# A change to a kernel

A Trainium2 kernel in raw Bass. Each change is traced through the code before it is run; then its result is given, and at the end why.

## The inputs

From the reference program:

~~~python
D_MODEL = 1024
BATCH = 1
SEQ = 512
DEPTH = 1
MEM_LEN = 256
ATT_W = D_MODEL // 2
ATT_HD = 64
ATT_HEADS = ATT_W // ATT_HD
DILATED = ((128, 1), (512, 4), (2048, 16))
BLK = 128
ML_W = D_MODEL // 2
ML_HEADS = 4
ML_HD = ML_W // ML_HEADS
CHUNK = 128
CONV_K = 4
MIX_W = ATT_W + ML_W
SPLITS = [ATT_W, 2 * ATT_W, 3 * ATT_W, 3 * ATT_W + 2 * ML_W, 3 * ATT_W + 3 * ML_W, 3 * ATT_W + 4 * ML_W]
W_IN = 3 * ATT_W + 4 * ML_W + 2 * ML_HEADS
XA_HEADS = 4
XA_HD = D_MODEL // XA_HEADS
D_FF = ((8 * D_MODEL // 3 + 255) // 256) * 256
REL_BUCKETS = 32
REL_MAX_DIST = 2048
ALPHA = (2 * DEPTH) ** 0.25
BETA = (8 * DEPTH) ** -0.25
LN_EPS = 1e-5
NEG = -1e30
kernel_name = 'hymba_dilated_mlstm_macaron_deepnorm'
_drawn_inputs = setup_inputs
def setup_inputs(seed: int = 0) -> dict:
    key = jax.random.key(seed)
    ks = jax.random.split(key, 20)
    f32 = jnp.float32
    nrm = lambda k, shape, scale: jax.random.normal(k, shape, f32) * scale
    return {
        'x': nrm(ks[0], (BATCH, SEQ, D_MODEL), 1.0),
        'mem': nrm(ks[1], (BATCH, MEM_LEN, D_MODEL), 1.0),
        'rel_bias': nrm(ks[2], (REL_BUCKETS, ATT_HEADS), 0.1),
        'ln_g': 1.0 + nrm(ks[3], (DEPTH, 4, D_MODEL), 0.02),
        'ln_b': nrm(ks[4], (DEPTH, 4, D_MODEL), 0.02),
        'ffn_w_gate': nrm(ks[5], (DEPTH, 2, D_MODEL, D_FF), D_MODEL ** -0.5),
        'ffn_w_up': nrm(ks[6], (DEPTH, 2, D_MODEL, D_FF), D_MODEL ** -0.5),
        'ffn_w_down': nrm(ks[7], (DEPTH, 2, D_FF, D_MODEL), BETA * D_FF ** -0.5),
        'w_in': nrm(ks[8], (DEPTH, D_MODEL, W_IN), D_MODEL ** -0.5),
        'conv_w': nrm(ks[9], (DEPTH, CONV_K, 2 * ML_W), CONV_K ** -0.5),
        'conv_b': nrm(ks[10], (DEPTH, 2 * ML_W), 0.02),
        'ig_bias': nrm(ks[11], (DEPTH, ML_HEADS), 0.1),
        'fg_bias': jnp.linspace(3.0, 6.0, ML_HEADS, dtype=f32)[None] + nrm(ks[12], (DEPTH, ML_HEADS), 0.1),
        'ml_norm_g': 1.0 + nrm(ks[13], (DEPTH, ML_W), 0.02),
        'w_out': nrm(ks[14], (DEPTH, MIX_W, D_MODEL), BETA * MIX_W ** -0.5),
        'xq_w': nrm(ks[15], (DEPTH, D_MODEL, D_MODEL), D_MODEL ** -0.5),
        'xkv_w': nrm(ks[16], (DEPTH, D_MODEL, 2 * D_MODEL), D_MODEL ** -0.5),
        'xo_w': nrm(ks[17], (DEPTH, D_MODEL, D_MODEL), BETA * D_MODEL ** -0.5),
    }
def setup_inputs(seed=0):
    import zlib
    import numpy as np
    out = dict(_drawn_inputs(seed))
    spreads = {}
    factors = {'rel_bias': 8.0, 'conv_b': 8.0, 'ig_bias': 8.0, 'ml_norm_g': 8.0}
    for name, (base, spread) in spreads.items():
        noise = np.random.default_rng([zlib.crc32(name.encode()), seed]).standard_normal(out[name].shape)
        drawn = base * np.exp(spread * noise) if base else spread * noise
        out[name] = __import__('jax').numpy.asarray(drawn.astype(out[name].dtype))
    for name, factor in factors.items():
        out[name] = (out[name] * factor).astype(out[name].dtype)
    return out
~~~

## The kernel

This version passes the check below. Parts that the changes do not touch are left out, as marked.

~~~python
import math
from contextlib import ExitStack
import concourse.bass as bass
from concourse import mybir
F32 = mybir.dt.float32
F32R = mybir.dt.float32r
ALU = mybir.AluOpType
ACT = mybir.ActivationFunctionType
AXX = mybir.AxisListType.X
P = 128
LN_EPS = 1e-5
MAX_F32 = 3.4e38
ALPHA = 2 ** 0.25
RAW = 3
SPL = 6
# ... lines 16 to 20 left out
def lin(const, per, i):
    return const if i is None else const + i * per
class Steps:
    def __init__(self, eng, sem):
        self.eng, self.sem, self.base, self.k = eng, sem, 0, 0
# ... lines 26 to 37 left out
def macaron_layer(nc, x, mem_cols, ln_g, ln_b, units, gate_cols, ig_bias, fg_bias, ml_g,
                  bias_by_key, lnm, conv_cols, g_rows, out):
    S, D = x.shape[1], x.shape[2]
    KT = D // P
    NB = S // P
    MB = mem_cols.shape[2] // P
    FT = FFN_TILES
    AH = bias_by_key.shape[0]
    AW = D // 2
    HD = AW // AH
    PAIRS = AH // 2
# ... lines 49 to 56 left out
    assert (S, D, MB, MW // MH, KT, HD, CK) == (512, 1024, 2, P, 8, 64, 4)
    assert FT % 3 == 1 and (FT - TAIL) % SPL == 0 and SPL == 2 * RAW
    U_F1 = KT - 4
    U_VA = U_F1 + 3 * FT
    U_QK = U_VA + 4
    U_C0 = U_QK + 2 * PAIRS
    U_VM = U_C0 + 2
    U_C1 = U_VM + 4
    U_OM = U_C1 + 2
    U_C2 = U_OM + 4
    U_XK = U_C2 + 4
    U_WO = U_XK + KT
    U_XV = U_WO + KT
    U_XQ = U_XV + KT
    U_XO = U_XQ + KT
    U_F2 = U_XO + KT
# ... lines 73 to 79 stand in the diff
    U_CONV = [U_C0, U_C0 + 1, U_C1, U_C1 + 1, U_C2, U_C2 + 1, U_C2 + 2, U_C2 + 3]
    G_QK = NB
    G_C0 = G_QK + 2 * PAIRS
    G_VM = G_C0 + 2
    G_C1 = G_VM + NB
    G_OM = G_C1 + 2
    G_C2 = G_OM + NB
    G_CONV = [G_C0, G_C0 + 1, G_C1, G_C1 + 1, G_C2, G_C2 + 1, G_C2 + 2, G_C2 + 3]
    def evacuated(g):
        return g + 1 if g < G_QK else g + 1 - 2 * PAIRS
    ctx = ExitStack()
    with ctx:
        KB = 1024
        start = -(-nc.sbuf_base // 64) * 64
# ... lines 94 to 107 left out
        whi = [sb(f"whi{s}", [P, D], F32R) for s in range(SPL)]
        wlo = [sb(f"wlo{s}", [P, D], F32R) for s in range(SPL)]
        raw = [sb(f"raw{s}", [P, D]) for s in range(RAW)]
# ... lines 111 to 140 left out
        vs = [at(f"vs{j}", [P, AH, 2 * HD], (hs_at if j < 2 else ar_at) + 4 * j * KB, F32R) for j in range(NB)]
# ... lines 142 to 163 left out
        qs = [[at(f"qs{s}_{e}", [P, S], heads_at[s][e], F32R) for e in range(2)] for s in range(2)]
# ... lines 165 to 181 left out
        kml = at("kml", [P, KT, MB * P], ar + 48 * KB, F32R)
        xph = [at(f"xph{s}", [P, MB, S], ar + (56 + 4 * s) * KB, F32R) for s in range(2)]
        xpl = [at(f"xpl{s}", [P, MB, S], ar + (67 + 21 * s) * KB, F32R) for s in range(2)]
        xp = [at(f"xp{s}", [P, MB * P], ar + (64 + s) * KB) for s in range(3)]
        vmh = at("vmh", [P, MB, D], ar + 72 * KB, F32R)
        vml = at("vml", [P, MB, D], hs_at + 16 * KB, F32R)
        qxh = [at(f"qxh{s}", [P, S], ar + (80 + 2 * s) * KB, F32R) for s in range(4)]
        qxl = [at(f"qxl{s}", [P, S], ar + (40 + 2 * s) * KB, F32R) for s in range(4)]
        squares = [at(f"squares{n}", [P, D], ar + (64 if n < 2 else 32) * KB) for n in range(4)]
        centered = [at(f"centered{n}", [P, D], ar + (68 if n < 2 else 36) * KB) for n in range(4)]
        cursor[0] += 185 * KB // 2
        assert cursor[0] <= start + size, (cursor[0], start + size)
        ps = [ctx.enter_context(nc.psum_tensor(f"ps{b}", [P, 512], F32)) for b in range(8)]
        def sem(name):
# ... lines 196 to 203 stand in the diff
        gb_in = sem("gb_in")
        wb_ready = sem("wb_ready")
        row_out = sem("row_out")
        pool_ok = sem("pool_ok")
        pool_step = sem("pool_step")
        hi_done = sem("hi_done")
        lo_done = sem("lo_done")
        unit_used = sem("unit_used")
        hhi_done = sem("hhi_done")
        hlo_done = sem("hlo_done")
        wg_hi_done = sem("wg_hi_done")
        wg_done = sem("wg_done")
        eg_ready = sem("eg_ready")
        h_done = sem("h_done")
        grp_done = sem("grp_done")
        acc_done = sem("acc_done")
        mean_done = sem("mean_done")
        rstd_done = sem("rstd_done")
        ln_done = sem("ln_done")
        out_ready = sem("out_ready")
        xtr_done = sem("xtr_done")
        xhi_done = sem("xhi_done")
# ... lines 226 to 228 left out
        head_hi_done = sem("head_hi_done")
        head_lo_done = sem("head_lo_done")
# ... lines 231 to 262 left out
        st_done = sem("st_done")
# ... lines 264 to 285 left out
        a_step = sem("a_step")
        v_step = sem("v_step")
        def transposed(n):
            i = n % NB
            p = ps[2 + n % 2][:, 0:(i + 1) * P]
            return p if i < 2 else p.rearrange("p (j c) -> p j c", c=P)
        def prob_blocks(pa, pb, i):
            if i < 2:
                return pa[:, i * P:(2 * i + 1) * P]
            return pb[:, 0:i + 1, (i - 2) * P:(i - 1) * P]
        block = ctx.enter_context(nc.Block())
        @block.sync
        def _(sp):
            def load(c, i=None):
                if i is not None or c >= RAW:
# ... lines 301 to 309 stand in the diff
                    load(c, i)
            for b in range(NB):
                for h in range(2):
                    c = slice(h * 512, h * 512 + 512)
                    sp.wait_ge(out_ready, 2 * b + h + 1)
                    sp.dma_start(out[0, b * P:(b + 1) * P, c], xn[:, b, c]).then_inc(row_out, 16)
            sp.wait_ge(row_out, 16 * 2 * NB)
        @block.gpsimd
        def _(pool):
            nc.gpsimd.memset(ident[:, :], 0.0).then_inc(pool_step, 1)
            pool.wait_ge(pool_step, 1)
            nc.gpsimd.affine_select(out=ident[:, :], in_=ident[:, :], compare_op=ALU.not_equal, fill=1.0,
                                    base=0, pattern=[[-1, P]], channel_multiplier=1).then_inc(pool_ok, 1)
            nc.gpsimd.memset(wg[:, :, :].bitcast(F32), 0.0).then_inc(pool_ok, 1)
            pool.wait_ge(lo_done, KT - 2)
# ... lines 325 to 339 left out
            for s in range(2):
                for e in range(2):
                    other = slice(HD - e * HD, P - e * HD)
# ... lines 343 to 379 left out
        def _(pe):
            mm = nc.tensor.matmul
            def need(u, i=None):
                pe.wait_ge(lo_done, lin(u + 1, SPL, i))
# ... lines 384 to 387 left out
            def cols_part(u, dst, xh, xl, k0, k1, rows=slice(None), used=True):
                s = u % SPL
                for k in range(k0, k1):
                    last = three(dst, whi[s][:, k * P:(k + 1) * P], wlo[s][:, k * P:(k + 1) * P],
# ... lines 392 to 395 left out
                pe.wait_ge(ln_done, NB * (n - 1) + b + 1)
                for k in range(KT):
                    last = nc.tensor.transpose(ps[2 * b + k // 4][:, (k % 4) * P:(k % 4 + 1) * P],
                                               xn[:, b, k * P:(k + 1) * P], ident[:, :])
                last.then_inc(xtr_done, 1)
            def ffn_up(n):
                u0, xh, xl = U_FFN[n], xth[3 * n], xtl[3 * n]
                def tile(f, i=None):
                    bank = 2 * (f % 3)
                    if i is not None or n or f >= 3:
                        pe.wait_ge(h_done, lin(FT * n + f - 2, 3, i))
                    need(u0 + 2 * f, i)
                    cols_part(u0 + 2 * f, ps[bank][:, :], xh, xl, 0, KT)
                    need(u0 + 2 * f + 1, i)
                    cols_part(u0 + 2 * f + 1, ps[bank + 1][:, :], xh, xl, 0, KT)
# ... lines 411 to 419 stand in the diff
                        mm(ps[u][:, :], whi[0][:, cols[u]], xl[:, 0, :], start=False, stop=False)
                    need(0)
                    for u in range(4):
                        last = mm(ps[u][:, :], wlo[0][:, cols[u]], xh[:, 0, :], start=False, stop=False)
                    last.then_inc(unit_used, 1)
                    for k in range(1, KT):
                        need(k)
                        for u in range(4):
                            cols = slice(u * P, (u + 1) * P)
                            last = three(ps[u][:, :], whi[k % SPL][:, cols], wlo[k % SPL][:, cols],
                                         xh[:, k, :], xl[:, k, :], False, k == KT - 1)
                        last.then_inc(unit_used, 1)
                else:
                    pe.wait_ge(xlo_done, NB * 2 + 2)
# ... lines 434 to 449 left out
            def product(n, k, b, start, stop, halves=(0, 1)):
                u0, nk, h0 = DOWN[n]
                u, s = u0 + k, (h0 + k) % SPL
                for half in halves:
                    c = slice(half * 512, half * 512 + 512)
                    last = three(ps[2 * b + half][:, :], hhi[s][:, b * P:(b + 1) * P],
                                 hlo[s][:, b * P:(b + 1) * P], whi[u % SPL][:, c], wlo[u % SPL][:, c],
                                 start, stop)
                return last
            def need_both(n, k, i=None):
                need(DOWN[n][0] + k, i)
                pe.wait_ge(hlo_done, lin(DOWN[n][2] + k + 1, SPL, i))
# ... lines 462 to 468 left out
            def down(n, order, first):
# ... lines 470 to 488 left out
                for b in range(NB):
                    for half in range(2):
                        end = b == NB - 1 and half == 1
                        for k in range(nk - TAIL, nk):
                            if b == 0 and half == 0:
                                need_both(n, k)
                            last = product(n, k, b, False, k == nk - 1, (half,))
                            if end:
                                last.then_inc(unit_used, 1)
                        if not end:
# ... lines 499 to 501 left out
            def rows_block(u0, b, dst, xh, xl):
                for t in range(4):
# ... lines 504 to 506 left out
                    for kk in range(2):
                        k = 2 * t + kk
                        last = three(dst, xh[:, k, b * P:(b + 1) * P], xl[:, k, b * P:(b + 1) * P],
                                     whi[s][:, kk * 512:(kk + 1) * 512], wlo[s][:, kk * 512:(kk + 1) * 512],
# ... lines 511 to 533 left out
            def bank_free(g):
                p, t = divmod(g - 2 - G_QK, 2)
                if g < G_QK + 2:
                    pe.wait_ge(v_lo_done, NB)
                elif p < PAIRS:
                    pe.wait_ge(head_hi_done, 6 * p + (2, 6)[t])
                    pe.wait_ge(head_lo_done, 4 * p + (2, 4)[t])
# ... lines 541 to 547 left out
            project(U_QK, G_QK)
            project(U_QK + 1, G_QK + 1)
# ... lines 550 to 556 left out
            def logits(n):
                h, i = divmod(n, NB)
                p, e = divmod(h, 2)
                if i == 0:
                    pe.wait_ge(head_hi_done, 6 * p + 4 + 2 * e)
                    pe.wait_ge(head_lo_done, 4 * p + 3 + e)
# ... lines 563 to 569 left out
                q = qs[p % 2][e][:, i * P:w]
# ... lines 571 to 615 left out
            project(U_QK + 2, G_QK + 2, 0, 2 * LEAD)
            for n in range(NA):
# ... lines 618 to 621 left out
                if n + LEAD < NA:
                    project(U_QK + 2 + t, G_QK + 2 + t, 2 * k, 2 * k + 2)
                else:
                    rows_group(U_VM, G_VM, n + LEAD - NA)
            for b in range(LEAD, NB):
                attention(NA + b - LEAD)
                rows_group(U_VM, G_VM, b)
            attention(NA + 2)
            def kq(h, j):
                s = NB * h + j
                if j == 0:
                    pe.wait_ge(conv_out, 2 * h + 2)
                if s < 2:
                    pe.wait_ge(lg_done, NA)
                else:
                    pe.wait_ge(st_done, s - 1)
# ... lines 638 to 644 stand in the diff
                    pe.wait_ge(att_out, AH)
                else:
# ... lines 647 to 652 stand in the diff
                                  vx[:, j, h, :], start=j == 0, stop=j == i)
                last.then_inc(mpv_done, 1)
            def mem_key(t):
                if t == 0:
                    pe.wait_ge(pj_ev, evacuated(G_C2 + 3))
                elif t >= 2:
                    pe.wait_ge(xk_ev, t - 1)
                need(U_XK + t)
                for half in range(2):
                    if t == 0:
                        pe.wait_ge(mlo_done, half + 1)
                    cols_part(U_XK + t, ps[6 + t % 2][:, 0:MB * P], mth, mtl, 4 * half, 4 * half + 4)
            for h in range(MH):
                kq(h, 0)
# ... lines 667 to 669 left out
                elif h == 1:
                    project(U_C2, G_C2)
                elif h == 3:
# ... lines 673 to 678 left out
                elif h == 1:
                    project(U_C2 + 1, G_C2 + 1)
                elif h == 3:
# ... lines 682 to 686 left out
                elif h == 1:
                    project(U_C2 + 2, G_C2 + 2)
                    project(U_C2 + 3, G_C2 + 3)
                elif h == 2:
# ... lines 691 to 696 left out
            def first(b):
                if b == 3:
                    pe.wait_ge(xk_ev, KT)
                elif b == 0:
                    pe.wait_ge(st_done, NB * MH)
                elif b == 2:
# ... lines 703 to 708 left out
            for k in range(KT):
# ... lines 710 to 713 left out
                for b in range(MB):
                    for half in range(2):
                        c = slice(half * 512, half * 512 + 512)
                        last = three(ps[2 * b + half][:, :], mth[:, k, b * P:(b + 1) * P],
                                     mtl[:, k, b * P:(b + 1) * P], whi[u % SPL][:, c], wlo[u % SPL][:, c],
# ... lines 719 to 729 left out
            for n in range(NX + 4):
# ... lines 731 to 741 left out
                elif n == NX - NB:
# ... lines 743 to 776 left out
                elif n < NX:
# ... lines 778 to 782 left out
                elif n == NX:
                    pe.wait_ge(xe_done, NX)
                    open_block(2, 0, 0, 2)
                elif n == NX + 1:
# ... lines 787 to 791 left out
        def _(act):
            step = Steps(act, a_step)
            def fn(*a, **k):
                return nc.scalar.activation(*a, **k)
            def split(c, i=None):
                if c >= U_END:
                    return
                act.wait_ge(raw_in[c % RAW], lin(16 * (c // RAW + 1), 16 * SPL // RAW, i))
                if i is not None or c >= SPL:
                    act.wait_ge(unit_used, lin(c - SPL + 1, SPL, i))
                fn(whi[c % SPL][:, :], raw[c % RAW][:, :], ACT.Copy).then_inc(hi_done, 1)
            def split_act(n, k, src, i=None):
                u0, nk, h0 = DOWN[n]
                if i is not None or k >= SPL:
                    act.wait_ge(unit_used, lin(u0 + k - SPL + 1, SPL, i))
                fn(hhi[(h0 + k) % SPL][:, :], src, ACT.Copy).then_inc(hhi_done, 1)
            def x_hi(n, b):
                act.wait_ge(xtr_done, NB * (n - 1) + b + 1)
                for h in range(2):
                    fn(xth[n][:, 4 * h:4 * h + 4, b * P:(b + 1) * P],
                       ps[2 * b + h][:, :].rearrange("p (k c) -> p k c", k=4), ACT.Copy).then_inc(xhi_done, 1)
            def inv_std(n, b):
                act.wait_ge(mean_done, NB * n + b + 1)
                step.link(fn(squares[n][:, :], xn[:, b, :], ACT.Square, bias=nmean[:, b:b + 1],
                             accum_out=sqsum[:, b:b + 1]))
                step.link(fn(rstd[:, b:b + 1], sqsum[:, b:b + 1], ACT.Ln, scale=1.0 / D, bias=eps_col[:, 0:1]))
                fn(rstd[:, b:b + 1], rstd[:, b:b + 1], ACT.Exp, scale=-0.5).then_inc(rstd_done, 1)
# ... lines 819 to 822 left out
            def split_h(n, k, i=None):
                act.wait_ge(h_done, lin(FT * n + k + 1, SPL, i))
                split_act(3 * n, k, h_tile(n, k, i), i)
            def split_mt(n, k):
                if n == 1 and k < PAIRS:
                    act.wait_ge(att_out, 2 * k + 2)
                else:
                    act.wait_ge(mt_ev, k + 1 - PAIRS if n == 1 else MH + k + 1)
                split_act(n, k, mt[n][:, k * S:(k + 1) * S])
            def ffn_up(n):
                u0 = U_FFN[n]
                act.preload_act_table_set("exp_and_others")
                def tile(f, i=None):
                    split(u0 + 2 * f + AHEAD, i)
                    act.wait_ge(unit_used, lin(u0 + 2 * f + 1, SPL, i) if n or f >= 2 or i is not None else KT)
                    if i is not None or n or f >= 3:
                        act.wait_ge(h_done, lin(FT * n + f - 2, 3, i))
                    fn(eg[n][f % 3][:, :], ps[2 * (f % 3)][:, :], ACT.Tanh, scale=0.5).then_inc(eg_ready, 1)
# ... lines 841 to 843 left out
                if n == 0:
                    act.wait_ge(small_in, 16 * SMALL)
                    act.wait_ge(pool_ok, 2)
                    fn(wg[:, :, 0:GW], wg_raw[:, :, :], ACT.Copy).then_inc(wg_hi_done, 1)
# ... lines 848 to 870 left out
            def tail(n):
                ut = DOWN[n][0] + DOWN[n][1] - TAIL
                split(ut + AHEAD)
                inv_std(n, 0)
                split(ut + AHEAD + 1)
                inv_std(n, 1)
                if n < 3:
                    x_hi(n + 1, 0)
                inv_std(n, 2)
                if n < 3:
                    x_hi(n + 1, 1)
                split(ut + AHEAD + 2)
                split(ut + AHEAD + 3)
                inv_std(n, 3)
# ... lines 885 to 901 stand in the diff
            ffn_down(0)
            def evacuate(g, dst, ready, value, func=ACT.Copy, scale=1.0, bank=None):
                act.wait_ge(ready, value)
                src = ps[6 + g % 2 if bank is None else bank][:, :]
                if len(dst.shape) == 3:
                    src = src.rearrange("p (h c) -> p h c", h=dst.shape[1])
                fn(dst, src, func, scale=scale).then_inc(pj_ev, 1)
            def va_block(b):
                ready = (grp_done, b + 1) if b < 3 else (unit_used, U_VA + 4)
                evacuate(b, vs[b][:, :, 0:HD], *ready, bank=2 * b)
            split(U_VA + 4)
            va_block(0)
            split(U_VA + 5)
            va_block(1)
# ... lines 916 to 921 left out
            fn(r_f[:, :], ps[1][32:GW, :], ACT.Copy).then_inc(f_ready, 1)
            fn(r_e[:, :], ps[1][96:64 + GW, :], ACT.Copy).then_inc(f_ready, 1)
            fn(r_a[:, :], ps[1][64:64 + MH, :], ACT.Copy).then_inc(f_ready, 1)
            def half(e):
                return slice(e * HD, e * HD + HD)
            def q_hi(p):
                act.wait_ge(unit_used, U_QK + 2 * p + 1)
                for e in range(2):
                    fn(qs[p % 2][e][half(e), :], ps[6 + G_QK % 2][half(e), :], ACT.Copy, scale=HD ** -0.5)\
                        .then_inc(head_hi_done, 1)
            def k_hi(p, e):
                act.wait_ge(unit_used, U_QK + 2 * p + 2)
                for d in (e, 1 - e):
                    fn(kh[p % 2][e][half(d), :], ps[7 - G_QK % 2][half(e), :], ACT.Copy).then_inc(head_hi_done, 1)
# ... lines 936 to 939 left out
            def conv_tanh(t):
                act.wait_ge(conv_y, t + 1)
                fn(craw[t % 2][:, CK - 1:], cy[t % 2][:, :], ACT.Tanh, scale=0.5).then_inc(conv_tanh_done, 1)
# ... lines 943 to 945 left out
            step.link(fn(r_e[:, :], r_e[:, :], ACT.Exp, scale=-1.0))
            fn(r_e[:, :], r_e[:, :], ACT.Ln, bias=1.0).then_inc(flog_done, 1)
            k_hi(0, 0)
            k_hi(0, 1)
            act.preload_act_table_set("exp_and_others")
            def exp_min():
                act.wait_ge(gcol_ready, 1)
                act.wait_ge(acol_done, 1)
                fn(emin[:, :, :], ps[5][:, 16:32].rearrange("p (b c) -> p b c", b=NB), ACT.Exp)\
                    .then_inc(emin_done, 1)
            def probs(n):
                w = (n % NB + 1) * P
                act.wait_ge(lg_done, n + 1)
                fn(lg[n % 3][:, 0:w], lg[n % 3][:, 0:w], ACT.Exp, bias=nmax[:, n:n + 1], scale=-1.0,
                   accum_out=rsum[:, n:n + 1]).then_inc(p_done, 1)
            def p_hi(n):
# ... lines 962 to 965 left out
                fn(prob_blocks(pah, pbh, i), transposed(n), ACT.Copy).then_inc(p_hi_done, 1)
            def part_copy(h):
                t, e = divmod(h, 2)
                act.wait_ge(pv_done, 2 * h + 2)
                fn(mt[1][half(e), t * S:(t + 1) * S], ps[4 + h % 2][half(1 - e), :], ACT.Copy).then_inc(part_done, 1)
            def mt_copy(h):
                act.wait_ge(ot_done, h + 1)
                t = PAIRS + h
                fn(mt[1][:, t * S:(t + 1) * S], ps[3][:, :], ACT.Copy).then_inc(mt_ev, 1)
            for n in range(NA):
                if n >= 2:
                    p_hi(n - 2)
                if n % NB == 3 and n >= 7:
                    part_copy((n - 7) // NB)
# ... lines 980 to 987 stand in the diff
                    conv_tile(1)
                if n in ATT_SPLITS:
                    split(U_QK + 5 + ATT_SPLITS.index(n))
                probs(n)
                if n == 2:
                    exp_min()
            conv_tanh(0)
            def vm_block(b):
                ready = (grp_done, 3 + b + 1) if b < 3 else (unit_used, U_VM + 4)
                evacuate(G_VM + b, vx[:, b, :, 0:P], *ready)
            def om_block(b):
                ready = (grp_done, 6 + b + 1) if b < 3 else (unit_used, U_OM + 4)
                evacuate(G_OM + b, om[:, b, :], *ready, func=ACT.Tanh, scale=0.5)
            act.wait_ge(pool_ok, 3)
# ... lines 1002 to 1012 left out
            def weights(h, j):
# ... lines 1014 to 1018 left out
                if s >= 2:
                    act.wait_ge(st_done, s - 1)
                last = fn(ew[j % 2][:, 0:P], gdiag[:, s, :], ACT.Exp, scale=-1.0, bias=acol[:, j, h:h + 1])
                if j < NB - 1:
                    last = fn(ew[j % 2][:, P:S - j * P], gsp[:, h, (j + 1) * P:S], ACT.Exp, scale=-1.0,
                              bias=acol[:, j, h:h + 1])
                last.then_inc(e_done, 1)
            def head_std(h0, h1):
                act.wait_ge(hvar_done, h1)
                step.link(fn(hrs[:, h0:h1, :], hmv[:, h0:h1, :, 1], ACT.Ln, bias=eps_col[:, 0:1]))
                fn(hrs[:, h0:h1, :], hrs[:, h0:h1, :], ACT.Exp, scale=-0.5).then_inc(hr_done, 1)
            def mem_hi(b):
                act.wait_ge(mem_in, 16)
                fn(mth[:, 4 * b:4 * b + 4, :], memn[:, 4 * b:4 * b + 4, :], ACT.Copy).then_inc(mhi_done, 1)
            def key_tile(t):
                act.wait_ge(unit_used, U_XK + t + 1)
                fn(km[:, t, :], ps[6 + t % 2][:, 0:MB * P], ACT.Copy).then_inc(xk_ev, 1)
# ... lines 1036 to 1101 left out
            def key_hi(half):
                act.wait_ge(xk_ev, KT)
                act.wait_ge(ln_done, NB * 2)
                rows = slice(4 * half, 4 * half + 4)
                fn(kmh[:, rows, :], km[:, rows, :], ACT.Copy).then_inc(xk_hi_done, 1)
            for k in range(KT):
# ... lines 1108 to 1110 left out
                elif k >= 6:
                    key_hi(k - 6)
            act.wait_ge(unit_used, U_XV + KT)
            for b in range(MB):
                for h in range(2):
                    fn(vmh[:, b, h * 512:(h + 1) * 512], ps[2 * b + h][:, :], ACT.Copy).then_inc(xv_ev, 1)
            def query(t):
                act.wait_ge(unit_used, U_XQ + t + 1)
                fn(qxh[t % 4][:, :], ps[6 + t % 2][:, :], ACT.Copy, scale=XSCALE).then_inc(xq_ev, 1)
# ... lines 1120 to 1123 left out
            for n in range(NX + 5):
                if n % 2 == 0 and 2 <= n <= 12:
                    query(1 + n // 2)
                if 2 <= n < NX + 2:
# ... lines 1128 to 1131 left out
                    fn(xph[h % 2][:, :, i * P:(i + 1) * P],
                       ps[2 + n % 2][:, 0:MB * P].rearrange("p (b c) -> p b c", b=MB), ACT.Copy).then_inc(xt_ev, 1)
                if n < NX:
# ... lines 1135 to 1137 left out
                    fn(xp[n % 3][:, :], ps[n % 2][:, 0:MB * P], ACT.Exp, bias=nmax[:, n:n + 1],
# ... lines 1139 to 1141 left out
                if n >= 7 and (n - 7) % NB < 2:
                    h, c = divmod(n - 7, NB)
                    t = 2 * h + c
                    act.wait_ge(xo_ready, t + 1)
                    fn(mt[2][:, t * S:(t + 1) * S], ps[4 + c][:, :], ACT.Copy).then_inc(mt_ev, 1)
                if n in SPLIT_STEPS:
                    split_mt(2, SPLIT_STEPS.index(n))
            mt_down(2)
            x_hi(3, 3)
            ffn_up(1)
            ffn_down(1)
        @block.vector
        def _(dve):
            v = nc.vector
            step = Steps(dve, v_step)
            def split(c, i=None):
                if c >= U_END:
                    return
                dve.wait_ge(hi_done, lin(c + 1, SPL, i))
                v.tensor_tensor(wlo[c % SPL][:, :], raw[c % RAW][:, :], whi[c % SPL][:, :].bitcast(F32),
                                ALU.subtract).then_inc(lo_done, 1)
            def split_act(n, k, src, i=None):
                u0, nk, h0 = DOWN[n]
                s = (h0 + k) % SPL
                dve.wait_ge(hhi_done, lin(h0 + k + 1, SPL, i))
                v.tensor_tensor(hlo[s][:, :], src, hhi[s][:, :].bitcast(F32), ALU.subtract).then_inc(hlo_done, 1)
            def x_lo(n, b):
                for h in range(2):
                    dve.wait_ge(xhi_done, KT + 2 * (NB * (n - 1) + b) + h + 1)
                    blk = (slice(None), slice(4 * h, 4 * h + 4), slice(b * P, (b + 1) * P))
                    last = v.tensor_tensor(xtl[n][blk], ps[2 * b + h][:, :].rearrange("p (k c) -> p k c", k=4),
                                           xth[n][blk].bitcast(F32), ALU.subtract)
                last.then_inc(xlo_done, 1)
            def norm(n, b):
                for h in range(2):
                    if b < NB - 1 or h == 0:
# ... lines 1178 to 1182 left out
                    half = xn[:, b, h * 512:(h + 1) * 512]
                    step.inc(v.scalar_tensor_tensor(out=half, in0=half, scalar=ALPHA, in1=ps[2 * b + h][:, :],
                                                    op0=ALU.mult, op1=ALU.add, accum_out=xsum[:, b, h:h + 1]))
                dve.wait_ge(v_step, step.base + step.k)
                v.tensor_scalar(nmean[:, b:b + 1], xsum[:, b, 0:1], xsum[:, b, 1:2], -1.0 / D, ALU.add, ALU.mult)\
# ... lines 1188 to 1190 left out
                step.link(v.scalar_tensor_tensor(out=centered[n][:, :], in0=xn[:, b, :], scalar=nmean[:, b:b + 1],
                                                 in1=gb[:, 0, :], op0=ALU.add, op1=ALU.mult))
                dve.wait_ge(rstd_done, NB * n + b + 1)
                if n < 3:
                    v.scalar_tensor_tensor(out=xn[:, b, :], in0=centered[n][:, :], scalar=rstd[:, b:b + 1],
                                           in1=gb[:, 1, :], op0=ALU.mult, op1=ALU.add).then_inc(ln_done, 1)
                else:
                    for h in range(2):
                        c = slice(h * 512, h * 512 + 512)
                        v.scalar_tensor_tensor(out=xn[:, b, c], in0=centered[n][:, c], scalar=rstd[:, b:b + 1],
                                               in1=gb[:, 1, c], op0=ALU.mult, op1=ALU.add).then_inc(out_ready, 1)
# ... lines 1202 to 1206 left out
            def ffn_up(n):
                u0 = U_FFN[n]
                def tile(f, i=None):
# ... lines 1210 to 1212 left out
                    dve.wait_ge(eg_ready, lin(FT * n + f + 1, 3, i))
                    step.link(v.scalar_tensor_tensor(out=e[:, :], in0=e[:, :], scalar=1.0, in1=ps[bank][:, :],
                                                     op0=ALU.add, op1=ALU.mult))
                    dve.wait_ge(unit_used, lin(u0 + 2 * f + 2, SPL, i) if n or f or i is not None else KT)
                    dst = hb[n][:, f * S:(f + 1) * S] if i is None else hb[n][:, bass.ds(f * S + i * (3 * S), S)]
                    v.scalar_tensor_tensor(out=dst, in0=e[:, :], scalar=0.25, in1=ps[bank + 1][:, :],
                                           op0=ALU.mult, op1=ALU.mult).then_inc(h_done, 1)
                for f in range(3):
                    tile(f)
                if n == 0:
                    dve.wait_ge(wg_hi_done, 1)
                    v.tensor_tensor(wg[:, :, 64:], wg_raw[:, :, :], wg[:, :, 0:GW].bitcast(F32), ALU.subtract)\
# ... lines 1225 to 1249 left out
            def tail(n):
                ut = DOWN[n][0] + DOWN[n][1] - TAIL
                split(ut + AHEAD)
                norm(n, 0)
                split(ut + AHEAD + 1)
                norm(n, 1)
                if n < 3:
                    x_lo(n + 1, 0)
                norm(n, 2)
                if n < 3:
                    x_lo(n + 1, 1)
                split(ut + AHEAD + 2)
                split(ut + AHEAD + 3)
                norm(n, 3)
                if n < 3:
# ... lines 1265 to 1279 stand in the diff
            ffn_down(0)
            def v_lo(b):
                dve.wait_ge(pj_ev, b + 1)
                src = ps[2 * b][:, :].rearrange("p (h c) -> p h c", h=AH)
                v.tensor_tensor(vs[b][:, :, HD:], src, vs[b][:, :, 0:HD].bitcast(F32), ALU.subtract)\
                    .then_inc(v_lo_done, 1)
            split(U_VA + 4)
            v_lo(0)
            split(U_VA + 5)
            v_lo(1)
            x_lo(1, 3)
            v_lo(2)
            split(U_VA + 6)
            split(U_VA + 7)
# ... lines 1294 to 1305 stand in the diff
                                kh[p % 2][e][half(e), :].bitcast(F32), ALU.subtract).then_inc(head_lo_done, 1)
            for s in range(2):
                step.link(v.memset(craw[s][:, 0:CK - 1], 0.0))
            step.link(v.memset(r_one[:, :], 1.0))
            split(U_QK + 4)
            dve.wait_ge(f_ready, 2)
            step.link(v.scalar_tensor_tensor(out=r_f[:, :], in0=r_f[:, :], scalar=gbias[:, 1:2], in1=r_e[:, :],
                                             op0=ALU.add, op1=ALU.add))
            v.scalar_tensor_tensor(out=r_e[:, :], in0=r_f[:, :], scalar=-1.0, in1=r_f[:, :],
                                   op0=ALU.mult, op1=ALU.max).then_inc(fabs_done, 1)
# ... lines 1316 to 1322 stand in the diff
            step.link(v.tensor_tensor_scan(r_sum[:, :], r_one[:, :], r_f[:, :], 0.0, ALU.mult, ALU.add))
            dve.wait_ge(ig_done, 1)
            step.link(v.tensor_tensor(r_a[:, :], r_ig[:, :], r_sum[:, :], ALU.subtract))
            step.link(v.tensor_tensor_scan(grow[:, :], r_a[:, :], r_a[:, :], 0.0, ALU.max, ALU.max))
            v.scalar_tensor_tensor(out=r_f[:, :], in0=r_sum[:, :], scalar=-1.0, in1=grow[:, :],
                                   op0=ALU.mult, op1=ALU.subtract).then_inc(rows_done, 1)
            k_lo(0, 0)
            k_lo(0, 1)
            def logits(n):
                h, i = divmod(n, NB)
                w = (i + 1) * P
                dve.wait_ge(lg_ready, n + 1)
                if i == 0:
                    dve.wait_ge(wb_ready, h + 1)
                if n >= 3:
# ... lines 1338 to 1341 left out
            def scale_p(n):
# ... lines 1343 to 1345 left out
                v.tensor_scalar(lg[n % 3][:, 0:w], lg[n % 3][:, 0:w], rinv[:, n:n + 1], None, ALU.mult)\
                    .then_inc(p_scaled, 1)
            def p_lo(n):
                dve.wait_ge(p_hi_done, n + 1)
                v.tensor_tensor(prob_blocks(pal, pbl, n % NB), transposed(n),
                                prob_blocks(pah, pbh, n % NB).bitcast(F32), ALU.subtract).then_inc(p_lo_done, 1)
            def add_part(h):
                t, e = divmod(h, 2)
                dve.wait_ge(part_done, h + 1)
                o = mt[1][half(e), t * S:(t + 1) * S]
                v.tensor_tensor(o, ps[4 + h % 2][half(e), :], o, ALU.add).then_inc(att_out, 1)
            def conv(t):
# ... lines 1358 to 1360 left out
                step.link(v.tensor_scalar(y[:, :], r[:, 0:S], ccol[:, c:c + 1],
                                          ccol[:, CK * KT + c:CK * KT + c + 1], ALU.mult, ALU.add))
                for j in range(1, CK):
                    last = v.scalar_tensor_tensor(out=y[:, :], in0=r[:, j:j + S], scalar=ccol[:, KT * j + c:KT * j + c + 1],
                                                  in1=y[:, :], op0=ALU.mult, op1=ALU.add)
# ... lines 1366 to 1368 left out
            def silu(t):
# ... lines 1370 to 1373 left out
                v.scalar_tensor_tensor(out=qk[t % 4][:, :], in0=e, scalar=1.0, in1=y[:, :],
                                       op0=ALU.add, op1=ALU.mult).then_inc(conv_out, 1)
            for n in range(NA):
                logits(n)
                if n >= 1:
                    scale_p(n - 1)
                if n >= 2:
                    p_lo(n - 2)
                if n == 2:
                    dve.wait_ge(gcol_ready, 1)
                    v.tensor_copy(acol[:, :, :], ps[5][:, 0:16].rearrange("p (b c) -> p b c", b=NB))\
                        .then_inc(acol_done, 1)
                if n % NB == 3 and n >= 7:
                    add_part((n - 7) // NB)
# ... lines 1388 to 1397 stand in the diff
            silu(0)
            p_lo(NA - 2)
            conv(1)
            split(U_VM + 4)
            split(U_VM + 5)
            p_lo(NA - 1)
            silu(1)
            split(U_VM + 6)
            split(U_VM + 7)
            def sigmoid_om(b):
                dve.wait_ge(pj_ev, evacuated(G_OM + b))
                v.tensor_scalar(om[:, b, :], om[:, b, :], 1.0, 0.5, ALU.add, ALU.mult).then_inc(om_done, 1)
            def weigh(h, j):
                s = NB * h + j
# ... lines 1412 to 1418 left out
                v.scalar_tensor_tensor(out=pt[(NA + s) % PTS][:, 0:w], in0=ps[j % 2][:, 0:w], scalar=float(P) ** -0.5 / 4,
                                       in1=ew[j % 2][:, 0:w], op0=ALU.mult, op1=ALU.mult).then_inc(st_done, 1)
            def gated(h):
# ... lines 1422 to 1428 left out
                for c in range(2):
                    step.inc(v.scalar_tensor_tensor(out=den[:, 2 * c:2 * c + 2], in0=num[c], scalar=-1.0,
                                                    in1=emin[:, 2 * c:2 * c + 2, h], op0=ALU.mult, op1=ALU.max))
# ... lines 1432 to 1437 left out
                for i in range(NB):
                    last = v.scalar_tensor_tensor(out=o[:, i, :], in0=ps[4 + i // 2][:, 256 * (i % 2):256 * (i % 2) + P],
                                                  scalar=den[:, i:i + 1], in1=om[:, i, h * P:(h + 1) * P],
                                                  op0=ALU.mult, op1=ALU.mult)
# ... lines 1442 to 1454 left out
            def head_norm(h):
# ... lines 1456 to 1458 left out
                for i in range(NB):
                    step.inc(v.tensor_scalar(o[:, i, :], o[:, i, :], hmv[:, h, i, 0:1], hrs[:, h, i:i + 1],
                                             ALU.subtract, ALU.mult))
                dve.wait_ge(v_step, step.k + step.base)
                gain = mlg[:, h * P:(h + 1) * P].unsqueeze(1).to_broadcast([P, NB, P])
                v.tensor_tensor(o[:, :, :], o[:, :, :], gain, ALU.mult).then_inc(hn_done, 1)
            def mem_lo(b):
                dve.wait_ge(mhi_done, b + 1)
                rows = slice(4 * b, 4 * b + 4)
                v.tensor_tensor(mtl[:, rows, :], memn[:, rows, :], mth[:, rows, :].bitcast(F32), ALU.subtract)\
# ... lines 1469 to 1533 left out
            def key_lo(half):
                dve.wait_ge(xk_hi_done, half + 1)
                rows = slice(4 * half, 4 * half + 4)
                v.tensor_tensor(kml[:, rows, :], km[:, rows, :], kmh[:, rows, :].bitcast(F32), ALU.subtract)\
                    .then_inc(xk_lo_done, 1)
            def query_lo(t):
                dve.wait_ge(xq_ev, t + 1)
                v.scalar_tensor_tensor(out=qxl[t % 4][:, :], in0=ps[6 + t % 2][:, :], scalar=XSCALE,
                                       in1=qxh[t % 4][:, :].bitcast(F32), op0=ALU.mult, op1=ALU.subtract)\
                    .then_inc(xq_lo_done, 1)
            for k in range(KT):
# ... lines 1545 to 1547 left out
                elif k >= 6:
                    key_lo(k - 6)
            for b in range(MB):
                for h in range(2):
                    dve.wait_ge(xv_ev, 2 * b + h + 1)
                    c = slice(h * 512, (h + 1) * 512)
                    v.tensor_tensor(vml[:, b, c], ps[2 * b + h][:, :], vmh[:, b, c].bitcast(F32), ALU.subtract)\
# ... lines 1555 to 1559 left out
            def xp_lo(m):
# ... lines 1561 to 1563 left out
                v.tensor_tensor(xpl[h % 2][blk], ps[2 + m % 2][:, 0:MB * P].rearrange("p (b c) -> p b c", b=MB),
                                xph[h % 2][blk].bitcast(F32), ALU.subtract).then_inc(xt_lo_done, 1)
# ... lines 1566 to 1569 left out
            def divide_x(n):
                dve.wait_ge(xe_done, n + 1)
                step.link(v.reciprocal(rinv[:, n:n + 1], rsum[:, n:n + 1]))
                v.tensor_scalar(xp[n % 3][:, :], xp[n % 3][:, :], rinv[:, n:n + 1], None, ALU.mult)\
                    .then_inc(xp_done, 1)
            for n in range(NX + 2):
# ... lines 1576 to 1587 left out
                if n in SPLIT_STEPS:
                    split_mt(2, SPLIT_STEPS.index(n))
# ... lines 1590 to 1605 left out
def kernel(**inputs):
# ... lines 1607 to 1629 left out
    units = [np.concatenate([x_cols[:, k], gate[:, k, 0:P], up[:, k, 0:P], gate[:, k, P:], up[:, k, P:]], axis=1)
             for k in range(dim // P)]
    units += ffn(0, 2) + rows4(2 * att)
    for t in range(att // P):
        units += [cols(w_in, t), cols(w_in, att // P + t)]
    def conv_pair(h):
        return [cols(w_in, 3 * att // P + h), cols(w_in, 4 * att // P + h)]
    units += conv_pair(0) + rows4(5 * att) + conv_pair(1) + rows4(6 * att) + conv_pair(2) + conv_pair(3)
    units += [cols(xkv, t) for t in range(dim // P)] + rows(a['w_out'][0]) + rows(xkv[:, dim:])
    units += [cols(a['xq_w'][0], t) for t in range(dim // P)] + rows(a['xo_w'][0]) + ffn(1, 0)
# ... lines 1640 to 1645 left out
    named = [('x', x), ('mem_cols', by_k(a['mem'][0].T)), ('ln_g', a['ln_g']), ('ln_b', a['ln_b']),
             ('units', np.stack(units)), ('gate_cols', gate_cols), ('ig_bias', a['ig_bias']),
# ... lines 1648 to 1659 left out
~~~

## The check

Each version is built for the chip and then run in the instruction-level simulator with its race detector on. The run must end, and the outputs must be finite and agree with the reference within bounds. A version can fail by a data race, a semaphore race, a deadlock, NaN or inf, wrong values, a read of memory that it has not written, or a refusal by the build. The simulator fills memory that was never written with NaN and refuses most reads of bytes that still belong to an earlier tile.

## Change 1, to the kernel above

~~~diff
--- before.py
+++ after.py
@@ -73,7 +73,7 @@
     U_END = U_F2 + 3 * FT
     U_FFN = [U_F1, U_F2]
     assert units.shape[0] == U_END and U_END % SPL == 0
-    SPLIT_STEPS = [9, 10, 12, 13]
+    SPLIT_STEPS = [9, 10, 11, 12]
     LEAD = 2
     ATT_SPLITS = [1, 5, 9, 13, 17, 21, 25, 27, 29]
     DOWN = [(U_F1 + 2 * FT, FT, 0), (U_WO, KT, FT), (U_XO, KT, FT + KT), (U_F2 + 2 * FT, FT, FT + 2 * KT)]
@@ -196,8 +196,6 @@
             return ctx.enter_context(nc.semaphore(name))
         x_in = [sem(f"x_in{b}") for b in range(NB)]
         raw_in = [sem(f"raw_in{s}") for s in range(RAW)]
-        first_x_in = sem("first_x_in")
-        first_hi_done = sem("first_hi_done")
         wb_in = [sem(f"wb_in{s}") for s in range(2)]
         small_in = sem("small_in")
         mem_in = sem("mem_in")
@@ -301,9 +299,7 @@
                     sp.wait_ge(lo_done, lin(c - RAW + 1, SPL, i))
                 src = units[c] if i is None else units[bass.ds(c + i * SPL, 1)].rearrange("a p c -> (a p) c")
                 sp.dma_start(raw[c % RAW][:, :], src).then_inc(raw_in[c % RAW], 16)
-            sp.dma_start(raw[0][:, 0:S], units[0][:, 0:S]).then_inc(first_x_in, 16)
-            sp.dma_start(raw[0][:, S:], units[0][:, S:]).then_inc(raw_in[0], 16)
-            for c in range(1, SPL):
+            for c in range(SPL):
                 load(c)
             with sp.Fori(1, U_END // SPL) as i:
                 for c in range(SPL):
@@ -411,9 +407,8 @@
                 if n == 0:
                     cols = [slice(u * P, (u + 1) * P) for u in range(4)]
                     pe.wait_ge(hi_done, 1)
+                    pe.wait_ge(xhi_done, 1)
                     for u in range(4):
-                        if u == 2:
-                            pe.wait_ge(first_hi_done, 1)
                         mm(ps[u][:, :], whi[0][:, cols[u]], xh[:, 0, :], start=True, stop=False)
                     pe.wait_ge(first_lo_done, 1)
                     for u in range(4):
@@ -638,7 +633,6 @@
                 mm(ps[j % 2][:, 0:S - j * P], qk[(2 * h + 1) % 4][:, j * P:(j + 1) * P],
                    qk[(2 * h) % 4][:, j * P:S], start=True, stop=True).then_inc(kq_done, 1)
             def numerators(h):
-                pe.wait_ge(st_done, NB * (h + 1))
                 if h == 0:
                     pe.wait_ge(pj_ev, evacuated(G_VM + NB - 1))
                     pe.wait_ge(pool_ok, 3)
@@ -647,6 +641,7 @@
                     pe.wait_ge(fin1_done, h)
                 for i in range(NB):
                     c = 256 * (i % 2)
+                    pe.wait_ge(st_done, NB * h + i + 1)
                     for j in range(i + 1):
                         slot = (NA + NB * h + j) % PTS
                         last = mm(ps[4 + i // 2][:, c:c + P + 1], pt[slot][:, (i - j) * P:(i - j + 1) * P],
@@ -885,17 +880,13 @@
                 if n < 3:
                     x_hi(n + 1, 2)
             def split_opening(k):
-                if k == 0:
-                    act.wait_ge(first_x_in, 16)
-                else:
-                    act.wait_ge(raw_in[k % RAW], 16 * (k // RAW + 1))
+                act.wait_ge(raw_in[k % RAW], 16 * (k // RAW + 1))
                 fn(xth[0][:, k, :], raw[k % RAW][:, 0:S], ACT.Copy).then_inc(xhi_done, 1)
                 if k == 0:
-                    act.wait_ge(raw_in[0], 16)
+                    return
                 if k >= SPL:
                     act.wait_ge(unit_used, k - SPL + 1)
-                end = 256 if k == 0 else 512
-                fn(whi[k % SPL][:, 0:end], raw[k % RAW][:, S:S + end], ACT.Copy).then_inc(hi_done, 1)
+                fn(whi[k % SPL][:, 0:512], raw[k % RAW][:, S:], ACT.Copy).then_inc(hi_done, 1)
             for k in range(KT):
                 split_opening(k)
             ffn_up(0)
@@ -980,8 +971,8 @@
                 p, m = divmod(n + LEAD, 8)
                 if m == 4 and p < PAIRS - 1:
                     q_hi(p + 1)
-                elif m < 2 and 0 < p < PAIRS:
-                    k_hi(p, m)
+                elif m in (0, 2) and 0 < p < PAIRS:
+                    k_hi(p, m // 2)
                 elif n == NA - 4 - LEAD:
                     conv_tile(0)
                 elif n == NA - LEAD:
@@ -1265,15 +1256,13 @@
                     x_lo(n + 1, 2)
             step.link(v.memset(eps_col[:, :], LN_EPS))
             dve.wait_ge(raw_in[0], 16)
-            v.tensor_copy(whi[0][:, 256:512], raw[0][:, S + 256:]).then_inc(first_hi_done, 1)
+            v.tensor_copy(whi[0][:, 0:512], raw[0][:, S:]).then_inc(hi_done, 1)
             for k in range(KT):
                 dve.wait_ge(xhi_done, k + 1)
                 last = v.tensor_tensor(xtl[0][:, k, :], raw[k % RAW][:, 0:S], xth[0][:, k, :].bitcast(F32), ALU.subtract)
                 if k == 0:
                     last.then_inc(first_lo_done, 1)
                 dve.wait_ge(hi_done, k + 1)
-                if k == 0:
-                    dve.wait_ge(first_hi_done, 1)
                 v.tensor_tensor(wlo[k % SPL][:, 0:512], raw[k % RAW][:, S:], whi[k % SPL][:, 0:512].bitcast(F32),
                                 ALU.subtract).then_inc(lo_done, 1)
             ffn_up(0)
@@ -1294,12 +1283,11 @@
             v_lo(3)
             def half(e):
                 return slice(e * HD, e * HD + HD)
-            def q_lo(p):
-                for e in range(2):
-                    dve.wait_ge(head_hi_done, 6 * p + 1 + e)
-                    v.scalar_tensor_tensor(out=qs[p % 2][e][half(1 - e), :], in0=ps[6 + G_QK % 2][half(e), :],
-                                           scalar=HD ** -0.5, in1=qs[p % 2][e][half(e), :].bitcast(F32),
-                                           op0=ALU.mult, op1=ALU.subtract).then_inc(head_lo_done, 1)
+            def q_lo(p, e):
+                dve.wait_ge(head_hi_done, 6 * p + 1 + e)
+                v.scalar_tensor_tensor(out=qs[p % 2][e][half(1 - e), :], in0=ps[6 + G_QK % 2][half(e), :],
+                                       scalar=HD ** -0.5, in1=qs[p % 2][e][half(e), :].bitcast(F32),
+                                       op0=ALU.mult, op1=ALU.subtract).then_inc(head_lo_done, 1)
             def k_lo(p, e):
                 dve.wait_ge(head_hi_done, 6 * p + 4 + 2 * e)
                 v.tensor_tensor(kl[p % 2][e][half(e), :], ps[7 - G_QK % 2][half(e), :],
@@ -1316,7 +1304,8 @@
             dve.wait_ge(f_ready, 3)
             v.scalar_tensor_tensor(out=r_ig[:, :], in0=ps[1][0:MH, :], scalar=gbias[:, 0:1], in1=r_a[:, :],
                                    op0=ALU.add, op1=ALU.add).then_inc(ig_done, 1)
-            q_lo(0)
+            q_lo(0, 0)
+            q_lo(0, 1)
             dve.wait_ge(flog_done, 1)
             step.link(v.scalar_tensor_tensor(out=r_f[:, :], in0=r_f[:, :], scalar=0.0, in1=r_e[:, :],
                                              op0=ALU.min, op1=ALU.subtract))
@@ -1388,10 +1377,10 @@
                 if n in ATT_SPLITS:
                     split(U_QK + 5 + ATT_SPLITS.index(n))
                 p, m = divmod(n + LEAD, 8)
-                if m == 4 and p < PAIRS - 1:
-                    q_lo(p + 1)
-                elif m < 2 and 0 < p < PAIRS:
-                    k_lo(p, m)
+                if m in (4, 6) and p < PAIRS - 1:
+                    q_lo(p + 1, m // 2 - 2)
+                elif m in (0, 2) and 0 < p < PAIRS:
+                    k_lo(p, m // 2)
                 if n == 29:
                     conv(0)
             scale_p(NA - 1)
~~~

### Trace

1. The hunks, in order.
- `SPLIT_STEPS` goes from `[9, 10, 12, 13]` to `[9, 10, 11, 12]`. It touches `mt[2]`, `hhi`/`hlo`, and the counts of `mt_ev`, `hhi_done` and `hlo_done`.
- Semaphores `first_x_in` and `first_hi_done` are removed.
- SP loads unit 0 with the ordinary `load(0)` into `raw[0]`, with one increment of 16 on `raw_in[0]`.
- PE waits `hi_done` 1 and `xhi_done` 1, then reads all of `whi[0][:, 0:512]` into banks 0 to 3.
- `numerators` swaps one wait on `st_done` for one per `i`. This touches `pt` and banks 4 and 5.
- ACT `split_opening(0)` writes only `xth[0][:, 0, :]` and returns. Later k write `whi[k % SPL][:, 0:512]` and increment `hi_done`.
- ACT `k_hi` moves from m = 0, 1 to m = 0, 2.
- DVE copies `whi[0][:, 0:512]` and increments `hi_done`.
- `q_lo` is split by `e` and runs at m = 4 and 6. `k_lo` runs at m = 0 and 2.

2. `SPLIT_STEPS`. ACT copies `mt[2]` tiles at n = 7, 8, 11, 12 (t = 0, 1, 2, 3), from `n >= 7 and (n - 7) % NB < 2`. `split_mt(2, k)` waits `mt_ev` at `MH + k + 1`. At n = 11, k = 2 needs tile t = 2, and the printed ACT loop issues that copy just before the split. At n = 12, k = 3 needs t = 3, issued in the same trip. Could DVE now block in trip 11 on `hhi_done` while ACT waits for `xo_ready` 3? Tile t = 2 belongs to head 1, whose probabilities are n = 4 to 7, far behind DVE's trip 11. The DVE and PE lines that set the exact lag are left out. The printed lines show no cycle.

3. Opening loads. `load(c)` skips its wait for c = 0, 1, 2, and `load(3)` waits `lo_done` 1. ACT reads `raw[0][:, 0:S]`, and DVE waits `xhi_done` 1 before the subtraction that precedes its `lo_done`. Two of DVE's three reads of `raw[0]` come earlier on its own queue, and the third is the instruction that increments `lo_done`. Overwriting `raw[0]` stays behind its readers on the intended counts. `raw_in[0]` now gets 16 per load, as `16 * (k // RAW + 1)` expects: 16 at k = 0, 32 at k = 3, 48 at k = 6.

4. Who increments `hi_done`? DVE issues `v.tensor_copy(whi[0][:, 0:512], raw[0][:, S:]).then_inc(hi_done, 1)`. ACT issues `fn(whi[k % SPL][:, 0:512], ...).then_inc(hi_done, 1)` for k = 1 to 7. The total over the opening is 1 + 7 = 8, so later `lin(c + 1, SPL, i)` counts are not shifted. But the first unit of the count now comes from a different engine than the second.

5. Is DVE's increment ordered before ACT's first one? ACT's path is: wait `raw_in[0]` 16, copy `xth[0][:, 0, :]`, return, wait `raw_in[1]` 16, copy `xth[0][:, 1, :]`, copy `whi[1]`, increment `hi_done`. No wait in it names a semaphore raised by DVE; the first wait on `unit_used` in `split_opening` comes at k = 6. DVE's path is: memset `eps_col`, wait `raw_in[0]` 16, copy `whi[0]`, increment. The architecture page of the Trainium skill states that the engines run in parallel and synchronise only through semaphores. Nothing orders the two increments, in either direction.

6. What does that do to PE? `pe.wait_ge(hi_done, 1)` is meant to cover `whi[0]`. If ACT's k = 1 copy finishes first, the value 1 means `whi[1]` is ready and says nothing of `whi[0]`. The added `pe.wait_ge(xhi_done, 1)` covers only `xth[0][:, 0, :]`. Next, `mm(ps[u][:, :], whi[0][:, cols[u]], xh[:, 0, :], start=True, ...)` reads all of `whi[0][:, 0:512]`. The later `first_lo_done` wait does not protect these four matmuls. The wait can therefore be met by either of two increments.

7. The same holds in DVE. At k = 0, `dve.wait_ge(hi_done, k + 1)` guards the read of `whi[0]` just written by DVE. ACT's k = 1 increment can satisfy it as well. The vector page of the skill warns that DRAIN does not make a same-engine read-after-write safe; the `xtl` instruction stands between the two, which helps the data on the chip but does not make the semaphore's meaning unique. At k = 1 the wait for 2 could also be met by ACT's k = 1 and k = 2 as far as the count alone tells.

8. Is the bad order likely in simulated time? DVE needs one 512-column fp32 copy after `raw_in[0]`. ACT needs an `xth` copy, the arrival of unit 1, another `xth` copy and then `whi[1]`. DVE would normally be first, so wrong numbers are unlikely in a plain run. The ambiguity is in the code all the same, since it exists on every schedule as two unordered increments feeding one threshold.

9. `numerators`. Trip i reads slots j = 0 to i of head h, and now waits `st_done` `NB * h + i + 1`: for h = 0, values 1, 2, 3, 4. DVE alone raises `st_done` in j order, so each slot is written before it is read. Regions i = 0 and 1 share bank 4, but region 0's group has ended before region 1's `start` clears the bits. The last wait equals the old one, so `mpv_done` keeps its meaning. This closes.

10. Attention evacuations. For pair 1, `q_hi(1)` falls at n = 2, `q_lo(1, 0)` at n = 2 and `q_lo(1, 1)` at n = 4. `k_hi`/`k_lo(1, 0)` fall at n = 6 and `(1, 1)` at n = 8. `logits` of head 2 (n = 8) needs `head_hi_done` 10 and `head_lo_done` 7, both produced by trip 6. Head 3 (n = 12) needs 12 and 8, produced by trip 8. `bank_free` asks 8 and 6 for the q bank (ready by n = 4), and 12 and 8 for the k bank (ready by n = 8). The first q bank reuse after them starts at n + LEAD = 8, the k bank at 12, which is n = 10. The ACT `elif` cases at n = 26 (p = 3, m = 4) and n = 30 (p = 4, m = 0) are still reached. The counts close.

11. Weighing. Steps 2, 3, 9 and 10 show no fault in the printed lines. Steps 4 to 7 show `hi_done` raised by DVE and ACT with no order, and waits at 1 that either can meet. It occurs at the very start, before anything else in the diff. The data race on `whi[0]` follows from the same fault, but only through the ambiguous wait. The forecast is a semaphore race on `hi_done`, reported during the opening.

Verdict before the run: it fails with a semaphore race (chance of passing: 5 in 100).

### Result

The version failed with a semaphore race.

~~~text
SemaphoreRace: Activation (I-4690) increments semaphore 116:hi_done from 1 to 2 and is not ordered after PE (I-387)'s wait for it >= 1, which can be met by DVE (I-6035) (incremented it to 1) and also by this update: on hardware the wait may pass after either.
~~~

## Why change 1 failed

Another version passed the same check. Against the failing version:

~~~diff
--- before.py
+++ after.py
@@ -204,6 +204,7 @@
         row_out = sem("row_out")
         pool_ok = sem("pool_ok")
         pool_step = sem("pool_step")
+        first_hi_done = sem("first_hi_done")
         hi_done = sem("hi_done")
         lo_done = sem("lo_done")
         unit_used = sem("unit_used")
@@ -406,7 +407,7 @@
                     cols_part(u0 + 2 * f + 1, ps[bank + 1][:, :], xh, xl, 0, KT)
                 if n == 0:
                     cols = [slice(u * P, (u + 1) * P) for u in range(4)]
-                    pe.wait_ge(hi_done, 1)
+                    pe.wait_ge(first_hi_done, 1)
                     pe.wait_ge(xhi_done, 1)
                     for u in range(4):
                         mm(ps[u][:, :], whi[0][:, cols[u]], xh[:, 0, :], start=True, stop=False)
@@ -1148,7 +1149,7 @@
             def split(c, i=None):
                 if c >= U_END:
                     return
-                dve.wait_ge(hi_done, lin(c + 1, SPL, i))
+                dve.wait_ge(hi_done, lin(c, SPL, i))
                 v.tensor_tensor(wlo[c % SPL][:, :], raw[c % RAW][:, :], whi[c % SPL][:, :].bitcast(F32),
                                 ALU.subtract).then_inc(lo_done, 1)
             def split_act(n, k, src, i=None):
@@ -1256,13 +1257,16 @@
                     x_lo(n + 1, 2)
             step.link(v.memset(eps_col[:, :], LN_EPS))
             dve.wait_ge(raw_in[0], 16)
-            v.tensor_copy(whi[0][:, 0:512], raw[0][:, S:]).then_inc(hi_done, 1)
+            v.tensor_copy(whi[0][:, 0:512], raw[0][:, S:]).then_inc(first_hi_done, 1)
             for k in range(KT):
                 dve.wait_ge(xhi_done, k + 1)
                 last = v.tensor_tensor(xtl[0][:, k, :], raw[k % RAW][:, 0:S], xth[0][:, k, :].bitcast(F32), ALU.subtract)
                 if k == 0:
                     last.then_inc(first_lo_done, 1)
-                dve.wait_ge(hi_done, k + 1)
+                if k == 0:
+                    dve.wait_ge(first_hi_done, 1)
+                else:
+                    dve.wait_ge(hi_done, k)
                 v.tensor_tensor(wlo[k % SPL][:, 0:512], raw[k % RAW][:, S:], whi[k % SPL][:, 0:512].bitcast(F32),
                                 ALU.subtract).then_inc(lo_done, 1)
             ffn_up(0)
~~~

`v.tensor_copy(whi[0][:, 0:512], raw[0][:, S:]).then_inc(hi_done, 1)` on DVE and ACT's `.then_inc(hi_done, 1)` for k = 1 raise one semaphore. ACT reaches its increment after `raw_in[0]`, `raw_in[1]` and its own copies, with no wait on DVE or on PE. PE's `pe.wait_ge(hi_done, 1)` means "`whi[0]` is written", but either increment meets it. In the run DVE took the count to 1 and ACT took it from 1 to 2 with nothing placing that after PE's wait or after DVE's increment, which is the pair the message names. The rule, that a wait must not be met by different unordered updates, comes from the message.

In the passing kernel before the change, ACT alone raised `hi_done`, while DVE's copy of `whi[0][:, 256:512]` had its own `first_hi_done`.

The repair gives DVE's copy `first_hi_done` and makes PE and DVE's k = 0 wait on it. It lowers the other DVE waits by one, to `k` and `lin(c, SPL, i)`, because `hi_done` now counts ACT's copies from unit 1. This is a cure, since each count again has one in-order source.

A chip could be harmed: the overview page says engines synchronise only through semaphores, so PE may read `whi[0]` before DVE has written it. That needs DVE to lag several ACT copies, which is unlikely and was not run.

The trace in hindsight. Steps 4 to 6 decided it: two engines raise `hi_done`, no wait orders them, and PE's threshold of 1 accepts either. The message confirms exactly this pair. Recounted: 1 + 7 = 8 increments in the opening, `raw_in[0]` at 16, 32 and 48, `head_hi_done` 10 and `head_lo_done` 7 by trip 6, then 12 and 8 by trip 8.

Step 2 on how far DVE and PE lag, and step 10 on when the q and k banks are reused, rest partly on left-out lines. The other version passed with `SPLIT_STEPS`, the per-`i` wait in `numerators` and the new `q_lo`/`k_lo` timing unchanged, so the doubts about those are settled for the check. Step 7's ambiguous DVE wait has the same cause and is gone in the passing version.

To carry over. When a change moves the first increment of a counted semaphore to another engine, check that the other engine's next increment is ordered after the moved increment, or else after every wait for the first count; an unchanged total does not show this.
